# A change to a kernel

A Trainium2 kernel in Tile. Each change is traced through the code before it is run; then its result is given, and at the end why.

## The inputs

From the reference program:

~~~python
D_MODEL = 1024
BATCH = 1
SEQ = 256
DEPTH = 2
GRID_W = 64
CTX_LEN = 256
ATT_HEADS = 8
ATT_KV_HEADS = 2
ATT_HEAD_DIM = 64
ATT_GROUP = ATT_HEADS // ATT_KV_HEADS
WINDOW = 128
ATT_BLOCK = 128
ATT_SPAN = ATT_BLOCK + 2 * WINDOW
ROPE_THETA = 10000.0
ML_HEADS = 4
ML_QK_DIM = 64
ML_V_DIM = 128
ML_CHUNK = 64
ML_CONV = 5
GATE_CAP = 15.0
ATT_WIDTH = ATT_HEADS * ATT_HEAD_DIM
ATT_KV_WIDTH = ATT_KV_HEADS * ATT_HEAD_DIM
ML_QK_WIDTH = ML_HEADS * ML_QK_DIM
ML_WIDTH = ML_HEADS * ML_V_DIM
ML_GATES = 4 * ML_HEADS
MIX_WIDTH = ATT_WIDTH + ML_WIDTH
SPLIT_SIZES = (ATT_WIDTH, ATT_KV_WIDTH, ATT_KV_WIDTH, ML_QK_WIDTH, ML_QK_WIDTH, ML_WIDTH, ML_WIDTH, ML_GATES)
IN_WIDTH = ATT_WIDTH + 2 * ATT_KV_WIDTH + 2 * ML_QK_WIDTH + 2 * ML_WIDTH + ML_GATES
FFN_DIM = 2816
N_EXPERTS = 8
TOP_K = 2
EPS = 1e-6
HEAD_DIM = 64
N_MIX_HEADS = D_MODEL // HEAD_DIM
CONV_WIDTH = D_MODEL // 4
CONV_GROUPS = CONV_WIDTH // HEAD_DIM
RET_HEADS = (N_MIX_HEADS - CONV_GROUPS) // 2
def setup_inputs(seed=0):
    out = dict(first_inputs(seed))
    for name, value in second_inputs(seed + 1).items():
        if name != "x":
            out[name + "_2"] = value
    return out
def setup_inputs(seed=0):
    import zlib
    import numpy as np
    out = dict(_drawn_inputs(seed))
    spreads = {}
    factors = {'norm1_g': 3.488,
     'norm2_g': 3.143,
     'conv_b': 7.092,
     'attn_sink': 8.0,
     'g_att': 5.706,
     'g_ml': 7.583,
     'b_router': 8.0,
     'rel_bias_2': 5.198}
    for name, (base, spread) in spreads.items():
        noise = np.random.default_rng([zlib.crc32(name.encode()), seed]).standard_normal(out[name].shape)
        drawn = base * np.exp(spread * noise) if base else spread * noise
        out[name] = jnp.asarray(drawn.astype(out[name].dtype))
    for name, factor in factors.items():
        out[name] = (out[name] * factor).astype(out[name].dtype)
    return out
~~~

## The kernel

This version passes the check below. Parts that the changes do not touch are left out, as marked.

~~~python
from contextlib import ExitStack, contextmanager
import numpy as np
import concourse.bass as bass
import concourse.tile as tile
from concourse import mybir
from concourse.bass import ds
from concourse._compat import with_exitstack
F32 = mybir.dt.float32
F32R = mybir.dt.float32r
BF = mybir.dt.bfloat16
I32 = mybir.dt.int32
U32 = mybir.dt.uint32
AF = mybir.ActivationFunctionType
ALU = mybir.AluOpType
AX = mybir.AxisListType.X
PSUM = bass.MemoryType.PSUM
D = 1024
KC = 8
S = 256
T = 512
FF = 2816
NFC = FF // 128
# ... lines 23 to 32 stand in the diff
            ("ln1_g_2", 16), ("ln1_b_2", 16), ("ln2_g_2", 16), ("ln2_b_2", 16),
            ("conv_w_2", 12), ("ffn_conv_w_2", 132)]
VEC = {}
_o = 0
for _n, _r in VEC_ROWS:
    VEC[_n] = _o
    _o += _r
NV = _o
CBLOB = {}
_o = 0
for _n, _w in [("ident", 128), ("UO", 256), ("OL", 256), ("MF", 256), ("MB", 256), ("rope_p", 128),
               ("rope_c", 256), ("rope_s", 256), ("iota", 128)]:
    CBLOB[_n] = (_o, _w)
    _o += _w
# ... lines 47 to 55 left out
def constants():
# ... lines 57 to 71 left out
    P = np.zeros((128, 128), f)
    for m in range(128):
        b, d = divmod(m, 32)
        if d < 16:
            P[b * 32 + d + 16, m] = -1
        else:
            P[b * 32 + d - 16, m] = 1
    put("rope_p", P)
# ... lines 80 to 93 left out
    P = np.zeros((128, 128), f)
    for m in range(128):
        b, d = divmod(m, 64)
        if d < 32:
            P[b * 64 + d + 32, m] = -1
        else:
            P[b * 64 + d - 32, m] = 1
    put2("rot_p", P)
# ... lines 102 to 128 left out
def piece_list(name):
    if name == "w_mod":
        return [(0, 8, [(c * 256, 256)]) for c in range(24)]
    if name == "w_in":
# ... lines 133 to 136 left out
    if name in ("w_out", "w_out_2"):
# ... lines 138 to 140 left out
    if name == "ffn_w2":
        return [(k0, n, [(c * 256, 256)]) for k0, n in ((0, 8), (8, 8), (16, 6)) for c in range(4)]
    if name == "exp_w13":
        return [(k0, 4, [(c * 256, 256), (FF + c * 256, 256)]) for c in range(11) for k0 in (0, 4)]
# ... lines 145 to 158 left out
    if name == "w_down_2":
        return [(k0, n, [(c * 256, 256)]) for c in range(4) for k0, n in ((0, 8), (8, 8), (16, 6))]
    raise KeyError(name)
def piece_offsets(name):
    out, o = [], 0
    for k0, n, cols in piece_list(name):
        w = n * sum(c[1] for c in cols)
        out.append((o, n, w // n))
        o += 128 * w
    return out, o
def lay(name, w):
    parts = []
    for k0, n, cols in piece_list(name):
        rows = w[k0 * 128:(k0 + n) * 128].reshape(n, 128, -1)
        p = np.concatenate([rows[:, :, c:c + m] for c, m in cols], 2) if len(cols) > 1 else \
            rows[:, :, cols[0][0]:cols[0][0] + cols[0][1]]
# ... lines 175 to 187 stand in the diff
    dram = ctx.enter_context(tc.tile_pool(name="dr", bufs=1, space=bass.MemoryType.DRAM))
    NB = {"A": 2, "S": 3, "T": 2, "P": 1}
    turn = [0]
    def bank(tag="A"):
        return ps.tile([128, 512], F32, name="bk" + tag, tag=tag, bufs=NB[tag])
    def bank2():
        turn[0] += 1
        return bank("ASS"[turn[0] % 3])
    xT = cst.tile([128, KC, T], F32, name="xT")
    vec = cst.tile([128, NV], F32, name="vec")
    cb = cst.tile([128, NCB], F32, name="cb")
    nc.scalar.dma_start(vec, A["vecs"])
    nc.scalar.dma_start(cb[:, :NC1], A["consts"][:, :NC1])
    def C(n, lo=0, hi=None):
        o, w = CBLOB[n]
        return cb[:, o + lo:o + (w if hi is None else hi)]
    def vcol(n, j, k=1):
        return vec[:, VEC[n] + j:VEC[n] + j + k]
    ident = C("ident")
    ones = C("UO", 128)
# ... lines 208 to 215 stand in the diff
        which = 1 if kind == "raw" else 2
        turn = seq[kind] % sum(r[which] for r in rings)
        seq[kind] += 1
        for r in rings:
            if turn < r[which]:
                return r[0].tile([128, 2048 if kind == "raw" else 1024], dt, name=kind, tag=kind, bufs=r[which])
            turn -= r[which]
    def load(name, i, layer=None):
        offs, tot = piece_offsets(name)
        o, n, w = offs[i]
        src = A[name]
        raw = slot("raw", F32)
        base = o + (layer or 0) * tot
        nc.sync.dma_start(raw[:, :n * w], bass.AP(tensor=src.tensor, offset=src.offset + base,
# ... lines 230 to 253 left out
    def mm3(o, wh, wl, xh, xl, start, stop):
        PE.matmul(o, wh, xh, start=start, stop=False)
        PE.matmul(o, wh, xl, start=False, stop=False)
        PE.matmul(o, wl, xh, start=False, stop=stop)
    def mm3t(o, th, tl, wh, wl, start, stop):
        PE.matmul(o, th, wh, start=start, stop=False)
        PE.matmul(o, th, wl, start=False, stop=False)
        PE.matmul(o, tl, wh, start=False, stop=stop)
    def hilo(hi, lo, src, scale=None):
# ... lines 263 to 292 left out
    def mod_piece(l, i, whole=False, prompt=True):
        got = []
        def products():
            p = bank()
            if whole:
                raw, n, w = got
                for kc in range(KC):
                    PE.matmul(p[0:2, :256], condT[:, :, kc], raw[:, kc * w:(kc + 1) * w], start=kc == 0, stop=kc == KC - 1)
                m, sm = 2, ident[0:2, 0:2]
            else:
                wh, wl = got
                for kc in range(KC):
                    PE.matmul(p[0:4, :256], cond4[:, kc, :], wh[kc], start=kc == 0, stop=False)
                    PE.matmul(p[0:4, :256], cond4[:, kc, :], wl[kc], start=False, stop=kc == KC - 1)
# ... lines 307 to 322 left out
    def fill(n, whole=False, prompt=True):
        for j in range(min(n, len(todo))):
            for f in mod_piece(*todo.pop(0), whole, prompt)[1:]:
                f()
    def mod_scale(l, which, g):
        turn_mods()
        a = cst.tile([128, KC, 2], F32, name=f"A{l}{which}")
# ... lines 330 to 333 left out
    def rstd_of(o, p, eps):
        t = rows("sq", o.shape[-1])
        a = SC.activation(o, p, AF.Abs_reciprocal_sqrt, bias=small[:, eps:eps + 1])
        V.scalar_tensor_tensor(t, p, EPS[eps], o, op0=ALU.add, op1=ALU.mult)
        V.scalar_tensor_tensor(t, t, -0.5, o, op0=ALU.mult, op1=ALU.mult)
        return a, V.scalar_tensor_tensor(o, t, 1.5, o, op0=ALU.add, op1=ALU.mult)
    def early_table(src):
        SC.activation(small[:, 4:5], src[:, 0:1], AF.Abs_reciprocal_sqrt, bias=small[:, 0:1])
# ... lines 342 to 354 left out
    def adaln(N, a=None, b=None, full=None, idle=False):
        xa, seen, P, acc = [], [], [], []
        def chunk(c):
# ... lines 358 to 360 left out
            SC.activation(sq, xT[:, c, :N], AF.Square, scale=1.0 / 32.0)
            if idle:
                if not seen:
                    P.append(bank("T")[:, :N])
                PE.matmul(P[0], ones, sq, start=not seen, stop=len(seen) == KC - 1)
# ... lines 366 to 373 left out
            if len(seen) == KC - 1:
                P.append(bank("T")[:, :N])
                PE.matmul(P[0], ones, acc[0], start=True, stop=False)
            elif len(seen) == KC:
                PE.matmul(P[0], ones, sq, start=False, stop=True)
            for s, h in halves(N) if a is not None else []:
                SC.activation(xa[c][:, h], xT[:, c, h], AF.Copy, scale=a[:, c, s:s + 1])
        def factor():
            r = rows("rstd", N)
            rstd_of(r, P[0], 0)
# ... lines 384 to 400 left out
    def residual(l, c, p, N, j):
        for s in range(N // S):
            V.scalar_tensor_tensor(xT[:, c, s * S:(s + 1) * S], p[:, s * S:(s + 1) * S], mod[l][:, j + c, s:s + 1],
                                   xT[:, c, s * S:(s + 1) * S], op0=ALU.mult, op1=ALU.add)
    def gemm_fm(wh, wl, j, hi, lo, t0, N, p=None, start=True, stop=True, k0=0):
        if p is None:
            p = bank()[:, :N]
        n = len(wh)
        for kc in range(n):
            mm3(p, wh[kc][:, j * 128:(j + 1) * 128], wl[kc][:, j * 128:(j + 1) * 128],
                hi[k0 + kc][:, t0:t0 + N], lo[k0 + kc][:, t0:t0 + N], start and kc == 0, stop and kc == n - 1)
        return p
# ... lines 413 to 435 left out
    def token_mixing(l, last, hi, lo, after):
        NX = S if last else T
        mx = cur["b"]
        if True:
# ... lines 440 to 442 left out
            GP.dma_start(bg, bass.AP(tensor=A["b_gates"].tensor, offset=A["b_gates"].offset + 16 * l, ap=[[0, 128], [1, 16]]))
            snk = mx.tile([128, 8], F32, name="snk")
            GP.dma_start(snk, bass.AP(tensor=A["attn_sink"].tensor, offset=A["attn_sink"].offset + 8 * l, ap=[[0, 128], [1, 8]]))
            vm = mx.tile([128, 4, 4, 129], F32, name="vm")
            V.memset(vm[:, :, :, 128:129], 1.0)
            cin = [mx.tile([128, 2, 260], F32, name=f"cin{i}") for i in range(2)]
            for t in cin:
                V.memset(t[:, :, 0:2], 0.0)
                V.memset(t[:, :, 258:260], 0.0)
            qk = big("qk", (4, 2, S), F32)
            att = big("att", (4, 512), F32)
            hml = big("hml", (4, 512), F32)
            Kt = big("Kt")
            K1 = [Kt[:, g, :] for g in range(2)]
# ... lines 457 to 463 stand in the diff
            w = pieces(0, 1)
            pv = [bank(t)[:, :328] for t in "SSSP"]
            for kc in range(KC):
                for t in range(4):
                    mm3t(pv[t], hi[kc][:, t * 128:(t + 1) * 128], lo[kc][:, t * 128:(t + 1) * 128],
                         w[0][kc], w[1][kc], kc == 0, kc == KC - 1)
            for t in range(4):
                SC.copy(vtok[:, t, :], pv[t][:, :128])
                V.tensor_add(gsm[:, t, :], pv[t][:, 128:144], bg)
                SC.copy(vm[:, t, 0, 0:128], pv[t][:, 144:272])
                SC.copy(vm[:, t, 1, 0:56], pv[t][:, 272:328])
            IG = mx.tile([128, 4, 2, 4], F32, name="IG")
            LF = mx.tile([128, 4, 2, 4], F32, name="LF")
            AC = mx.tile([128, 4, 2, 4], F32, name="AC")
# ... lines 478 to 530 left out
            def mlstm_head(st, h):
# ... lines 532 to 567 left out
                def sums():
                    for t in range(2):
# ... lines 570 to 588 left out
                        hh = hml[:, 2 * st + t, h * 128:(h + 1) * 128]
# ... lines 590 to 598 left out
            def attend(g, qt, st):
                NK = 512 if st == 0 else 256
                k0 = 0 if st == 0 else 256
# ... lines 602 to 606 left out
                def unit(t, i):
                    hold = {}
                    u = 4 * t + i
                    def scores():
                        sp = bank("S")
                        q = qt[:, i, st * 256 + t * 128:st * 256 + t * 128 + 128]
                        PE.matmul(sp[:, :NK], q, K1[g][:, k0:k0 + NK], start=True, stop=False)
                        PE.matmul(sp[:, :NK], q, K2[g][:, k0:k0 + NK], start=False, stop=st == 1)
# ... lines 615 to 620 left out
                        P = hold["P"] = t2k("P")
                        SC.activation(P[:, :NK], sp[:, :NK], AF.Exp, bias=nm[:, u:u + 1], accum_out=den[:, u:u + 1])
                    def turned():
                        pt = bank("T")
                        for k in range(nk):
                            PE.transpose(pt[:, k * 128:(k + 1) * 128], hold["P"][:, k * 128:(k + 1) * 128], ident)
                        PT = hold["PT"] = t2k("PT")
                        (SC.copy if g or i % 2 else V.tensor_copy)(PT[:, :NK], pt[:, :NK])
                    def sums():
                        if not po:
                            po.append(bank("P"))
                        for k in range(nk):
                            PE.matmul(po[0][:, u * 64:(u + 1) * 64], hold["PT"][:, k * 128:(k + 1) * 128],
                                      vtok[:, (k0 // 128) + k, g * 64:(g + 1) * 64], start=k == 0, stop=k == nk - 1)
# ... lines 635 to 642 left out
                        for t in range(2):
                            V.tensor_mul(att[:, 2 * st + t, g * 256:(g + 1) * 256].rearrange("p (i e) -> p i e", e=64),
# ... lines 645 to 648 left out
            def values(t, w):
                p = bank()[:, :328]
                for kc in range(KC):
                    mm3t(p, hi[kc][:, t * 128:(t + 1) * 128], lo[kc][:, t * 128:(t + 1) * 128],
                         w[0][kc], w[1][kc], kc == 0, kc == KC - 1)
                SC.copy(vm[:, t, 1, 56:128], p[:, :72])
                SC.copy(vm[:, t, 2:4, 0:128], p[:, 72:].rearrange("p (h d) -> p h d", d=128))
            def queries(qt, j, w):
                p = gemm_fm(*w, j, hi, lo, 0, NX)
# ... lines 658 to 666 left out
            def out_gates(i, j, w):
                p = gemm_fm(*w, j, hi, lo, 0, NX)
# ... lines 669 to 678 left out
            def state():
                ktk = bank()
                for c in range(2):
                    for t in range(2):
                        PE.transpose(ktk[:, t * 256 + c * 128:t * 256 + c * 128 + 128], qk[:, 2 + c, 1, t * 128:(t + 1) * 128], ident)
                kw = [t2k("kw").rearrange("p (t e) -> p t e", t=2) for _ in range(2)]
                for d in range(2):
                    for t in range(2):
                        V.tensor_mul(kw[d][:, t, :].rearrange("p (h e) -> p h e", h=4),
                                     ktk[:, t * 256:(t + 1) * 256].rearrange("p (h e) -> p h e", h=4),
                                     WK[:, t, 4 * d:4 * d + 4][:, :, None].to_broadcast([128, 4, 64]))
                for c in range(2):
                    p = bank("T")
                    for s in range(2):
                        h = 2 * c + s
                        for d in range(2):
                            for t in range(2):
# ... lines 696 to 702 stand in the diff
            wh, wl = piece("w_in", 5, l)
            p = gemm_fm(wh, wl, 0, hi, lo, 0, T)
            kf = t2k("kf")
            SC.copy(kf, p)
            rope(kf[:, :S], kf[:, :S])
            for g in range(2):
                b = slice(64 * g, 64 * g + 64)
                o = slice(64 - 64 * g, 128 - 64 * g)
                SC.copy(K1[g][b, :], kf[b, :])
                V.tensor_sub(K2[g][b, :], kf[b, :], K1[g][b, :].bitcast(F32))
                SC.copy(K1[g][o, :], kf[b, :])
                V.tensor_sub(K2[g][o, :], kf[b, :], K1[g][b, :].bitcast(F32))
            def job(ids, fs, cost):
# ... lines 716 to 722 stand in the diff
                f()
            w = pieces(7)
            for j in range(2):
                conv_chunk(j, gemm_fm(*w, j, hi, lo, 0, NX), (0,) if last else (0, 1))
            gates()
            units = [u for st in sts for u in attend(0, Q[0], st)]
            jv = job((2, 3), [lambda w, t=t: values(t, w) for t in range(4)], 1.4)
            Q[1] = big("qst")
            jq = job((8,), [lambda w, j=j: queries(Q[1], j, w) for j in range(2)], NX // 256)
            mods = [mod_piece(*todo.pop(0)) for _ in range(FE[l])]
            run(units, [jv] + mods[0:3] + [jq] + mods[3:6])
            mods = mods[6:]
            mh, ml = act_pair()
            def finish(st, ml_part):
                tt = slice(2 * st, 2 * st + 2)
                cols = slice(st * S, st * S + S)
                def norms():
                    if not ml_part:
                        for t in range(2 * st, 2 * st + 2):
                            jk = t2k("jka")
                            SC.activation(jk, att[:, t, :], AF.Square, scale=float(512 ** -0.5), accum_out=ssa[:, t:t + 1])
                    x = ssm if ml_part else ssa
                    SC.activation(x[:, tt], x[:, tt], AF.Sqrt, bias=eps6)
                    V.reciprocal(x[:, tt], x[:, tt])
                    for t in range(2 * st, 2 * st + 2):
                        if not ml_part:
                            V.tensor_scalar(att[:, t, :], att[:, t, :], ssa[:, t:t + 1], None, op0=ALU.mult)
                        else:
                            V.tensor_mul(hml[:, t, :].rearrange("p (h d) -> p h d", h=4),
                                         hml[:, t, :].rearrange("p (h d) -> p h d", h=4),
                                         ssm[:, t, :][:, :, None].to_broadcast([128, 4, 128]))
                def turn(c):
                    p = bank("T")
                    for t in range(2):
                        src = att if c < 4 else hml
                        PE.transpose(p[:, t * 128:(t + 1) * 128], src[:, 2 * st + t, (c % 4) * 128:(c % 4 + 1) * 128], ident)
                    if c < 4:
                        z, g = p[:, :S], vcol("g_att", 4 * l + c)
                    else:
                        z, g = t1k("zz"), gh[:, 4 * l + c - 4:4 * l + c - 3]
                        V.scalar_tensor_tensor(z, om[:, c - 4, cols], 1.0, p[:, :S], op0=ALU.add, op1=ALU.mult)
                    SC.activation(mh[c][:, cols], z, AF.Copy, scale=g)
# ... lines 765 to 771 stand in the diff
            units, early, late = [], [], []
            for i, st in enumerate(sts):
                for k in range(8):
                    units += uh[4 * i + k:4 * i + k + 1] if k < 4 else []
                    units += ua[8 * i + k:8 * i + k + 1]
                    if k == 1:
                        units += early
                    if k == 3:
                        units += late
                    if k == 5 and st == 0:
                        units += finish(0, True)
                early, late = finish(st, True), finish(st, False)
# ... lines 784 to 797 stand in the diff
            P = [bank2()[:, :NX] for _ in range(2 * n)]
            for k in (4, 0):
                for c in range(2 * n):
                    wh, wl = w[c // 2]
                    gemm_fm(wh[k:k + 4], wl[k:k + 4], c % 2, mh, ml, 0, NX, P[c], k == 4, k == 0, k)
                    if k == 0:
                        residual(l, 2 * i + c, P[c], NX, 16)
                        after(2 * i + c)
# ... lines 806 to 812 stand in the diff
        for i in (0, 4):
            prefetch("w_mod", i, 0)
        prefetch("w_in", 0, 0)
        chunk, factor, _ = adaln(T)
        for c in range(KC):
            chunk(c)
        r = factor()
        xn = big8("xn")
        hi, lo = act_pair()
# ... lines 822 to 829 stand in the diff
                    split["w_in", i, 0] = piece("w_in", i, 0, room)
            for c in (2 * q, 2 * q + 1):
                V.tensor_mul(xn[c], xT[:, c, :], r)
            cc = slice(2 * q, 2 * q + 2)
            gv = vcol("norm1_g", 2 * q, 2)[:, :, None].to_broadcast([128, 2, 2])
            V.scalar_tensor_tensor(a[:, cc, :], mod[0][:, 8 + 2 * q:10 + 2 * q, :], 1.0, gv, op0=ALU.add, op1=ALU.mult)
            for c in (2 * q, 2 * q + 1):
                h = t2k("h")
                for s, k in halves(T):
                    if c < HA:
                        SC.activation(hi[c][:, k], xn[c][:, k], AF.Identity, scale=a[:, c, s:s + 1], bias=b[:, c, s:s + 1])
                    V.tensor_scalar(h[:, k], xn[c][:, k], a[:, c, s:s + 1], b[:, c, s:s + 1], op0=ALU.mult, op1=ALU.add)
                if c >= HA:
                    SC.copy(hi[c], h)
                V.tensor_sub(lo[c], h, hi[c].bitcast(F32))
        nc.sync.dma_start(cb[:, NC1:], A["consts"][:, NC1:])
        nxt = []
        def after(c):
            if not nxt:
# ... lines 849 to 858 stand in the diff
            G = []
            for i in range(k0 // 2, (k0 + n) // 2):
                w = [piece("ffn_w1", i), piece("ffn_w3", i)]
                if i == 0:
                    P4 = [bank2() for _ in range(4)]
                    for kc in range(KC):
                        for m in range(4):
                            wh, wl = w[m // 2]
                            gemm_fm(wh[kc:kc + 1], wl[kc:kc + 1], m % 2, hi, lo, 0, T, P4[m], kc == 0, kc == KC - 1, kc)
                sl = []
                for j in range(2):
                    p = P4[j] if i == 0 else gemm_fm(*w[0], j, hi, lo, 0, T, bank2())
                    s = t2k("sil")
                    SC.activation(s, p, AF.Silu)
                    sl.append(s)
                g = big("G")
                for j in range(2):
                    p = P4[2 + j] if i == 0 else gemm_fm(*w[1], j, hi, lo, 0, T, bank2())
                    V.tensor_mul(sl[j], sl[j], p)
                    hilo(g[:, 2 * j, :], g[:, 2 * j + 1, :], sl[j])
                    G.append((g[:, 2 * j, :], g[:, 2 * j + 1, :]))
                fill(FD[i], False, False)
            if k0 == 16:
                nxt = adaln(T, *mod_scale(1, 1, "norm1_g"))
            for c in range(4):
                wh, wl = piece("ffn_w2", (0 if k0 == 0 else 4 if k0 == 8 else 8) + c)
                for j in range(2):
                    p = bank2()
                    for kc in range(n):
                        mm3(p, wh[kc][:, j * 128:(j + 1) * 128], wl[kc][:, j * 128:(j + 1) * 128],
                            G[kc][0], G[kc][1], kc == 0, kc == n - 1)
# ... lines 890 to 899 stand in the diff
        def after(c):
            if not nxt:
# ... lines 902 to 911 stand in the diff
        cmb = mp.tile([128, 2, 8], F32, name="cmb")
        sel8 = mp.tile([128, 2, 8], F32, name="sel8")
        rank = mp.tile([128, 2, 8], F32, name="rank")
        cmax = mp.tile([1, 1], I32, name="cmax")
        ring2 = mpx.enter_context(tc.tile_pool(name="ring2", bufs=1))
        rings.append((ring2,) + R2)
        rp = mp
        h32 = accY = xT[:, :, S:]
        wr = rp.tile([128, KC, 8], F32, name="wr")
        br = rp.tile([8, 1], F32, name="br")
        GP.dma_start(wr, A["w_router"].rearrange("(k p) e -> p k e", p=128))
        GP.dma_start(br, bass.AP(tensor=A["b_router"].tensor, offset=A["b_router"].offset, ap=[[1, 8], [1, 1]]))
        for i in range(NPRE):
            prefetch("exp_w13", i, 0)
# ... lines 926 to 929 left out
        for i in range(NS):
# ... lines 931 to 953 left out
        V.tensor_sub(rank, p[:, :16].rearrange("p (t e) -> p t e", t=2), sel8)
# ... lines 955 to 963 left out
        def choice():
# ... lines 965 to 971 left out
            for t in range(2):
                V.tensor_scalar(o1[:, t, :], o1[:, t, :], w2[:, t, 0:1], None, op0=ALU.mult)
                V.scalar_tensor_tensor(cmb[:, t, :], o2[:, t, :], w2[:, t, 1:2], o1[:, t, :], op0=ALU.mult, op1=ALU.add)
# ... lines 975 to 981 left out
        def gather(e):
            O = mp.tile([128, 2, 2, 128], F32R, name="O", bufs=1)
            for j in range(2):
                for t in range(2):
                    made[0] = V.tensor_scalar(O[:, t, j, :], C("iota"), rank[:, t, e + j:e + j + 1], sel8[:, t, e + j:e + j + 1],
# ... lines 987 to 997 left out
        def scatter(e, yh, yl, OT):
            for q in range(4):
# ... lines 1000 to 1005 left out
                ay = accY[:, 2 * q:2 * q + 2, :]
                pa = p.rearrange("p (a b) -> p a b", a=2)
                if e == 0:
                    SC.copy(ay, pa)
                elif e < 7:
                    V.tensor_add(ay, ay, pa)
                for d in range(2 if e == 7 else 0):
                    given(2 * q + d, pa[:, d, :])
                    nxt[0](2 * q + d)
        def given(c, y):
            V.scalar_tensor_tensor(xT[:, c, :S], y, mod[1][:, 40 + c, 0:1], xT[:, c, :S], op0=ALU.mult, op1=ALU.add)
        last, made = [None], [None]
        nx, back = gather(0), None
        with tc.issue_after(last[0].ins):
            choice()
# ... lines 1021 to 1030 stand in the diff
            for t in range(2):
                PE.matmul(p[:, 0:1], O[:, t, j, :].bitcast(F32), cmb[:, t, e:e + 1], start=t == 0, stop=t == 1)
            ws = mp.tile([128, 1], F32, name="ws", bufs=2)
            V.tensor_copy(ws, p[:, 0:1])
            p = bank("T")
            for t in range(2):
                PE.transpose(p[:, t * 128:(t + 1) * 128], O[:, t, j, :].bitcast(F32), ident)
            OT = mp.tile([128, S], F32R, name="OT", bufs=2)
            SC.copy(OT, p[:, :S])
            GT = []
            for i in range(11):
                p = bank()
                for k in range(2):
                    wh, wl = piece("exp_w13", 2 * i + k, e)
                    for kc in range(4):
                        mm3t(p, hg[0][:, 4 * k + kc, j, :], hg[1][:, 4 * k + kc, j, :], wh[kc], wl[kc],
                             k == 0 and kc == 0, k == 1 and kc == 3)
# ... lines 1048 to 1058 left out
                if i == ISC and back:
# ... lines 1060 to 1063 left out
            for i in range(11):
                if i == IGA and e == 1:
                    for k in range(i, i + NPRE):
                        prefetch("exp_w2", k, e)
                    nmax = nc.values_load(cmax[0:1, 0:1], min_val=0, max_val=256)
                    with tc.If(nmax > 128):
                        with tc.For_i(0, 8, 1) as ev:
                            overflow(tc, mp, bank, A, ev, rank, sel8, cmb, htk, accY, C, ident)
                if i == IGA and j == 1 and e < 7:
                    nx = gather(e + 1)
                if i == IGA and e == 7:
                    for c in range(KC):
                        given(c, accY[:, c, :])
                wh, wl = piece("exp_w2", i, e)
                for c in range(2):
                    gh_, gl_ = GT[i][0][:, c * 128:(c + 1) * 128], GT[i][1][:, c * 128:(c + 1) * 128]
                    for q in range(2):
                        mm3t(yb[q], gh_, gl_, wh[c][:, q * 512:(q + 1) * 512], wl[c][:, q * 512:(q + 1) * 512],
                             i == 0 and c == 0, i == 10 and c == 1)
            yh = mp.tile([128, D], F32R, name="yh")
            yl = mp.tile([128, D], F32R, name="yl")
            w = 512 if e < 7 else 256
            for q in range(0, D, w):
                sl, y = slice(q, q + w), yb[q // 512][:, q % 512:q % 512 + w]
                SC.activation(yh[:, sl], y, AF.Copy, scale=ws)
# ... lines 1089 to 1102 stand in the diff
    bias = b2.tile([128, 6, 384], F32, name="bias")
    cur.update(b=b2, w=b2, nb=4, n2=6, n1=NT1)
    def C2(n):
        o, w = CBLOB2[n]
        return cb2[:, o:o + w]
    def pair8():
        hi = b2.tile([128, KC, S], F32R, name="ph", tag="ph", bufs=2)
        lo = b2.tile([128, KC, S], F32R, name="pl", tag="pl", bufs=2)
        return [hi[:, c, :] for c in range(KC)], [lo[:, c, :] for c in range(KC)]
    X = [xT[:, c, :S] for c in range(KC)]
    hi, lo = pair8()
    r = nxt[1]()
# ... lines 1115 to 1121 stand in the diff
        GP.dma_start(rbt[0:32, :], A["rel_bias_2"])
        hk = b2.tile([128, 6, 256], F32, name="hk")
        def rows_of():
            p = bank("T")
            PE.matmul(p[0:6, :384], rbt, C2("buck")[0:33, :], start=True, stop=True)
            u = b2.tile([6, 384], F32, name="u")
            V.tensor_copy(u, p[0:6, :384])
            ud = dram.tile([6, 384], F32, name="ud")
            nc.sync.dma_start(ud, u)
            nc.sync.dma_start(hk, bass.AP(tensor=ud.tensor, offset=ud.offset, ap=[[1, 128], [384, 6], [1, 256]]))
        def spread(h):
            p = bank("T")
            PE.matmul(p[:, :256], C2("anti"), hk[:, h, :], start=True, stop=True)
            V.tensor_copy(bias[:, h, 128:384], p[:, :256])
            SC.copy(bias[:, h, 0:128], p[:, 128:256])
        return rows_of, spread
    def layernorm(l, which, final=False):
        g, b = f"ln{which}_g_2", f"ln{which}_b_2"
        sh = b2.tile([128, S], F32, name="lnsh")
        s12 = b2.tile([128, 2 * S], F32, name="lns")
        pp = []
        def squares(c):
            SC.activation(xT[:, c, S:], X[c], AF.Square, scale=1.0 / 32.0)
        def chunk(c, p):
# ... lines 1146 to 1150 left out
            if c == 2:
# ... lines 1152 to 1162 left out
                V.tensor_add(s12, xT[:, 0, :], xT[:, 1, :])
# ... lines 1164 to 1166 left out
            if c < KC - 2:
                V.tensor_add(s12, s12, xT[:, c, :])
# ... lines 1169 to 1175 left out
            PE.matmul(pp[0][:, S:2 * S], ones, xT[:, c, S:], start=False, stop=c == KC - 1)
        def rest():
# ... lines 1178 to 1183 left out
            for c in range(NZ):
                V.tensor_sub(X[c], X[c], mu)
            anchor[:] = rstd_of(r, v, 1)
            with tc.issue_after(anchor[1].ins):
                for c in range(KC):
                    if c >= NZ:
                        V.tensor_sub(X[c], X[c], mu)
                    z = xT[:, c, S:]
# ... lines 1192 to 1201 left out
                    elif c % 2:
                        nc.sync.dma_start(out[:, c - 1:c + 1, :], xT[:, c - 1:c + 1, :S])
            return hi, lo
        return chunk, rest
    def mixer(l, hi, lo, after):
        with tc.tile_pool(name=f"hm{l}", bufs=1, reuse_waits="tile") as mx:
# ... lines 1208 to 1210 left out
            def tok(P2, t3, w, k, t):
                for kc in k:
                    mm3t(P2[t], hi[kc][:, t * 128:(t + 1) * 128], lo[kc][:, t * 128:(t + 1) * 128],
                         w[0][kc], w[1][kc], kc == 0, kc == KC - 1)
                if kc == KC - 1:
# ... lines 1216 to 1228 left out
            def gemm(f):
                P = []
                def step(w, j):
                    if j == 0:
                        P.append(bank())
                    p = gemm_fm(*w, j, hi, lo, 0, S, P[0][:, j * S:(j + 1) * S])
# ... lines 1235 to 1260 left out
            def silu2(k0):
                def f(j, p):
                    SC.activation(rg[:, k0 + j, :], p, AF.Tanh, scale=0.5)
                    V.scalar_tensor_tensor(rg[:, k0 + j, :], rg[:, k0 + j, :], 1.0, p, op0=ALU.add, op1=ALU.mult)
# ... lines 1265 to 1278 left out
            def pair_bank(h):
                if h % 2 == 0:
                    po[0] = bank("P")
# ... lines 1282 to 1287 left out
            def retention(h):
# ... lines 1289 to 1297 left out
                def sums():
# ... lines 1299 to 1311 left out
                    SC.activation(st[:, 1, :], st[:, 1, :], AF.Sqrt, bias=small[:, 3:4], scale=4.0)
# ... lines 1313 to 1317 left out
            def moba(h):
                c, b = h // 2, slice(64 * (h % 2), 64 * (h % 2) + 64)
                hold = {}
                def scores():
# ... lines 1322 to 1330 left out
                    P = hold["P"] = t2k("P")
# ... lines 1332 to 1334 left out
                    for t, (c0, c1) in enumerate(((0, 128), (128, 384))):
                        SC.activation(P[:, c0:c1], z[:, c0:c1], AF.Exp, bias=m[:, t:t + 1],
                                      accum_out=den[0][:, t, h % 2:h % 2 + 1])
                def turned():
                    pt = bank("T")
                    for k in range(3):
                        PE.transpose(pt[:, k * 128:(k + 1) * 128], hold["P"][:, k * 128:(k + 1) * 128], ident)
# ... lines 1342 to 1366 left out
            P2 = [bank2()[:, :384] for _ in range(2)]
            for kc in range(KC):
                for t in range(2):
                    tok(P2, rv, w, (kc,), t)
            qk = [rotated(((qr, 0), (qr, 1))), rotated(((qr, 2), (kr, 0))), rotated(((kr, 1), (kr, 2)))]
            for i in range(2):
                for f in job(4 + i, qk[i])[1:]:
                    f()
            w2 = []
            PV = []
            def tok_step(k, t):
                if not PV:
                    PV.extend(bank()[:, :384] for _ in range(2))
                tok(PV, mv, w2, k, t)
# ... lines 1381 to 1398 stand in the diff
                for k0, k1 in ((0, 4), (6, 8), (4, 6)) if i == 0 else ((0, 4), (4, 8)):
                    for c in range(2 * n):
                        wh, wl = w[c // 2]
                        last = k0 == 4
                        gemm_fm(wh[k0:k1], wl[k0:k1], c % 2, mh, ml, 0, S, P[c], k0 == 0, last, k0)
                        if last:
                            after(2 * i + c, P[c])
                    if i == 0 and k0 == 0:
                        turn(ym, 2)
    def conv_ffn(l, hi, lo, after):
        with tc.tile_pool(name=f"cf{l}", bufs=1, reuse_waits="tile") as fp:
            ca = [fp.tile([128, 2, S + 2], F32, name=f"ca{i}") for i in range(2)]
            for t in ca:
                V.memset(t[:, :, 0:2], 0.0)
            F = []
            fh8, fl8 = pair8()
            for i in range(11):
                w = [piece("w_up_2", 2 * i, l)]
                if i == 0:
# ... lines 1418 to 1428 stand in the diff
                    for j in range(2):
                        gemm_fm(*w[0], j, hi, lo, 0, S, P[j])
                a = ca[i % 2]
                if i:
                    SC.copy(a[:, :, 2:], p.rearrange("p (j t) -> p j t", j=2))
                for j in range(0 if i else 2):
                    SC.copy(a[:, j, 2:], P[j])
                y = t2k("fy")
                for j in range(2):
                    w_ = lambda k: vcol("ffn_conv_w_2", 66 * l + 22 * k + 2 * i + j)
                    yj = y[:, j * S:(j + 1) * S]
                    V.tensor_scalar(yj, a[:, j, 0:S], w_(0), None, op0=ALU.mult)
                    for k in (1, 2):
                        V.scalar_tensor_tensor(yj, a[:, j, k:k + S], w_(k), yj, op0=ALU.mult, op1=ALU.add)
                SC.activation(y, y, AF.Gelu)
                if i:
                    w.append(piece("w_up_2", 2 * i + 1, l))
                    p = bank()
                    for j in range(2):
                        gemm_fm(*w[1], j, hi, lo, 0, S, p[:, j * S:(j + 1) * S])
                    V.tensor_mul(y, y, p)
                for j in range(0 if i else 2):
                    V.tensor_mul(y[:, j * S:(j + 1) * S], y[:, j * S:(j + 1) * S], P[2 + j])
# ... lines 1452 to 1458 left out
                    fh, fl = [[t[:, j, :] for j in range(2)] for t in (fh, fl)]
                F.append((fh, fl))
            for c in range(4):
                P2 = [bank2()[:, :S] for _ in range(2)]
                for q in range(3):
                    wh, wl = piece("w_down_2", 3 * c + q, l)
                    n = len(wh)
                    for j in range(2):
                        for kc in range(n):
                            k = 8 * q + kc
                            mm3(P2[j], wh[kc][:, j * 128:(j + 1) * 128], wl[kc][:, j * 128:(j + 1) * 128],
                                F[k // 2][0][k % 2], F[k // 2][1][k % 2], k == 0, k == NFC - 1)
                        if q == 2:
                            after(2 * c + j, P2[j])
# ... lines 1473 to 1490 stand in the diff
    e1 = ds(ev, 1)
    def tile_of(tag, shape, bufs=1):
        return mp.tile([128] + list(shape), F32, name="o" + tag, tag=tag, bufs=bufs)
    col = tile_of("ocol", (2, 3))
    for t in range(2):
        V.tensor_copy(col[:, t, 0:1], rank[:, t, e1])
        V.tensor_copy(col[:, t, 1:2], sel8[:, t, e1])
        V.tensor_copy(col[:, t, 2:3], cmb[:, t, e1])
        V.tensor_scalar(col[:, t, 0:1], col[:, t, 0:1], -128.0, None, op0=ALU.add)
    O4 = tile_of("O", (4, 128))
    O = O4[:, 0:2, :]
    for t in range(2):
        V.tensor_scalar(O[:, t, :], C("iota"), col[:, t, 0:1], col[:, t, 1:2], op0=ALU.is_equal, op1=ALU.mult)
# ... lines 1504 to 1523 left out
    def load(name, i):
# ... lines 1525 to 1527 left out
        src = A[name].rearrange("(e r) -> e r", r=tot)
# ... lines 1529 to 1533 left out
    for i in range(11):
        pp = bank()
        for k in range(2):
            w = load("exp_w13", 2 * i + k)
            for kc in range(4):
                PE.matmul(pp, hg[:, 4 * k + kc, :], w[:, kc, :], start=k == 0 and kc == 0, stop=k == 1 and kc == 3)
# ... lines 1540 to 1556 left out
    for d in range(KC):
        p = bank("T")
        PE.matmul(p[:, :S], y[:, d * 128:(d + 1) * 128], OT, start=True, stop=True)
        V.tensor_add(accY[:, d, :], accY[:, d, :], p[:, :S])
_IN = ["vecs", "consts", "consts2", "xT", "b_gates", "attn_sink", "b_router", "w_router", "rel_bias_2",
       "w_mod", "w_in", "w_out", "ffn_w1", "ffn_w3", "ffn_w2", "exp_w13", "exp_w2",
       "w_in_2", "w_out_2", "w_up_2", "w_down_2"]
def arrays_of(inputs):
# ... lines 1565 to 1568 left out
    xc = np.concatenate([f["x"][0], f["ctx"][0]], 0)
    a["xT"] = np.ascontiguousarray(xc.reshape(T, KC, 128).transpose(2, 1, 0))
# ... lines 1571 to 1573 left out
    for n in ("w_mod", "w_in", "w_out", "w_in_2", "w_out_2", "w_up_2", "w_down_2"):
# ... lines 1575 to 1580 left out
def kernel(**inputs):
# ... lines 1582 to 1590 left out
    with tile.TileContext(nc) as tc:
        tile_kernel(tc, aps, o)
# ... lines 1593 to 1595 left out
~~~

## The check

Each version is built for the chip and then run in the instruction-level simulator with its race detector on. The run must end, and the outputs must be finite and agree with the reference within bounds. A version can fail by a data race, a semaphore race, a deadlock, NaN or inf, wrong values, a read of memory that it has not written, or a refusal by the build. The simulator fills memory that was never written with NaN and refuses most reads of bytes that still belong to an earlier tile. Tile gives a tile its slot at its first write; tiles of one tag take their slots in the order in which the code first writes them, while other ready work may be reordered; a deadlock over slots is found when the kernel is built. The race detector takes semaphore waits and drains, with what follows from them, as order. Queue order serves between TensorE's matmuls and transposes, except in the row-tile case below; on another engine it does not order a compute instruction's write after an earlier compute instruction's read, whatever the distance. It also counts as data races, when nothing orders them, two engines on one PSUM bank and 32-partition quadrant, reads included; two matmuls from different row tiles of one tiling mode into one bank and quadrant; and two Pool instructions in which different Q7 cores both read or both write the same 16 partitions, the cores being counted from each operand's start partition. A wait on an engine's compute instruction covers its earlier compute instructions. Most reads of SBUF or PSUM bytes last written under another tensor's name are refused, padding included.

## Change 1, to the kernel above

~~~diff
--- before.py
+++ after.py
@@ -23,10 +23,9 @@
 NEG = -1.0e30
 ALPHA = (2.0 * 2) ** 0.25
 EPS = (1e-6, 1e-5)
-NPRE, R2, ISC, IGA = 3+int('42'[0]), (4, 2), 2, 3
+NPRE, R2, ISC, IGA = 7, (4, 2), 2, 3
 HA = 2
-FA = ((0, 0), (0, 0), (0, 0), (0, 0))
-NT1, KG, NZ, NS = 8, 1, 2, 1
+NT1, NZ, NS = 8, 2, 1
 FB, FC, FD, FE = 2, 2, (0, 1, 1, 1, 1, 1, 1, 1, 1, 1, 1), (12, 10)
 VEC_ROWS = [("c", 8), ("c_ctx", 8), ("norm1_g", 16), ("norm2_g", 16), ("final_g", 8), ("b_mod", 96),
             ("conv_w", 40), ("conv_b", 8), ("g_att", 8), ("g_ml", 8),
@@ -175,13 +174,9 @@
         parts.append(p.transpose(1, 0, 2).reshape(-1))
     return np.concatenate(parts)
 @with_exitstack
-def tile_kernel(ctx, tc, A, out, dbg=None, stop=None, mark=lambda s: None):
+def tile_kernel(ctx, tc, A, out):
     nc = tc.nc
     V, SC, PE, GP = nc.vector, nc.scalar, nc.tensor, nc.gpsimd
-    dbg = dbg or {}
-    def dump(name, ap):
-        if name in dbg:
-            nc.sync.dma_start(dbg[name], ap)
     cst = ctx.enter_context(tc.tile_pool(name="cst", bufs=1))
     ring = ctx.enter_context(tc.tile_pool(name="ring", bufs=1))
     ps = ctx.enter_context(tc.tile_pool(name="ps", bufs=1, space=PSUM))
@@ -208,8 +203,7 @@
     small = cst.tile([128, 8], F32, name="small")
     for i, e in enumerate(EPS + (4 * EPS[1],)):
         V.memset(small[:, (0, 1, 3)[i]:(0, 1, 3)[i] + 1], e)
-    V.memset(small[:, 2:3], 1.0)
-    eps6, eps5, one1 = small[:, 0:1], small[:, 1:2], small[:, 2:3]
+    eps6 = small[:, 0:1]
     rings = [(ring, 3, 8)]
     seq = {"raw": 0, "hl": 0}
     def slot(kind, dt):
@@ -457,7 +451,6 @@
             K2 = [Kt[:, 2 + g, :] for g in range(2)]
             def tmpm(tag, w=512, bufs=2, dt=F32):
                 return mx.tile([128, w], dt, name=tag, tag=tag, bufs=bufs)
-            mark(f"mix{l}.w_in")
             def pieces(*ids):
                 ws = [piece("w_in", i, l) for i in ids]
                 return sum((w[0] for w in ws), []), sum((w[1] for w in ws), [])
@@ -696,7 +689,6 @@
                                 PE.matmul(p[64 * s:64 * s + 64, d * 129:(d + 1) * 129], kw[d][:, t, 64 * h:64 * h + 64],
                                           vm[:, 2 + t, h, :], start=t == 0, stop=t == 1)
                     SC.copy(CA[:, c], p[:, :258].rearrange("p (d e) -> p d e", d=2))
-            mark(f"mix{l}.conv")
             w = pieces(4)
             for j in range(2):
                 conv_chunk(2 + j, gemm_fm(*w, j, hi, lo, 0, T), (0, 1))
@@ -716,7 +708,6 @@
                 w = []
                 return [cost, lambda: w.extend(pieces(*ids))] + [lambda f=f: f(w) for f in fs]
             run = runner()
-            mark(f"mix{l}.att0")
             sts = (0,) if last else (1, 0)
             Q = [big("qst"), None]
             for f in job((6,), [lambda w, j=j: queries(Q[0], j, w) for j in range(2)], 2)[1:]:
@@ -765,7 +756,6 @@
                     V.scalar_tensor_tensor(ml[c][:, cols], z, g, mh[c][:, cols].bitcast(F32), op0=ALU.mult, op1=ALU.subtract)
                 c0 = 4 if ml_part else 0
                 return [(norms, None, None)] + [(None, None, lambda c=c: (turn(c), turn(c + 1))) for c in (c0, c0 + 2)]
-            mark(f"mix{l}.att1")
             om = big("om", (4, 512), F32)
             ua = [u for st in sts for u in attend(1, Q[1], st)]
             uh = [mlstm_head(st, h) for st in sts for h in range(4)]
@@ -784,14 +774,10 @@
             jg = [job((9 + i,), [lambda w, j=j, i=i: out_gates(i, j, w) for j in range(2)], NX // 256) for i in range(2)]
             run([(None, None, state)] + units + [(None,) * 3] * 2, jg[:1] + mods[:1] + jg[1:] + mods[1:] +
                 [(2,) + mod_piece(*todo.pop(0), True)[1:] for _ in range(len(todo) if last else 0)])
-            mark(f"mix{l}.fin")
-            dump(f"att{l}", att)
-            dump(f"hml{l}", hml)
             for fs in late:
                 for f in fs:
                     if f:
                         f()
-        mark(f"mix{l}.w_out")
         turn_mods()
         for i, n in ((0, 2), (2, 1), (3, 1)):
             w = [piece("w_out", i + j, l) for j in range(n)]
@@ -806,7 +792,6 @@
     gh = cst.tile([128, 8], F32, name="gh")
     V.tensor_scalar(gh, vcol("g_ml", 0, 8), 0.5, None, op0=ALU.mult)
     todo += [(l, i) for l in range(2) for i in (0, 4, 1, 5, 2, 6, 3, 7) + tuple(range(8, 24))]
-    mark("mix0.ada")
     with phase("main", 10, 5, 3):
         for i in range(4):
             nc.sync.dma_start(xT[:, 2 * i:2 * i + 2, :], A["xT"][:, 2 * i:2 * i + 2, :])
@@ -822,8 +807,7 @@
         a = cst.tile([128, KC, 2], F32, name="A01")
         b = mod[0][:, 0:8, :]
         for q in range(4):
-            for f in FA[q]:
-                fill(1, f)
+            fill(2)
             if q == 0:
                 for i in range(2):
                     room = [big(n).rearrange("p a b -> p (a b)") for n in ("wh", "wl")]
@@ -849,10 +833,6 @@
                 nxt.extend(adaln(T, *mod_scale(0, 2, "norm2_g")))
             nxt[0](c)
         token_mixing(0, False, hi, lo, after)
-        dump("x1", xT)
-        if stop == "mix0":
-            return
-        mark("ffn0")
         fill(FB, True)
         hi, lo = nxt[2]()
         for k0, n in ((0, 8), (8, 8), (16, 6)):
@@ -890,10 +870,6 @@
                     residual(0, 2 * c + j, p, T, 40)
                     if k0 == 16:
                         nxt[0](2 * c + j)
-        dump("x2", xT)
-        if stop == "ffn0":
-            return
-        mark("mix1.ada")
         fill(FC, True)
         hi, lo = nxt[2]()
         nxt = []
@@ -902,10 +878,6 @@
                 nxt.extend(adaln(S, *mod_scale(1, 2, "norm2_g"), xT[:, :, S:]))
             nxt[0](c)
         token_mixing(1, True, hi, lo, after)
-    dump("x3", xT)
-    if stop == "mix1":
-        return
-    mark("moe.route")
     mpx = ExitStack()
     with phase("moe", 0, 3, 0) as mp:
         htk = mp.tile([128, 2, 2, D], F32R, name="htk")
@@ -1021,10 +993,7 @@
         with tc.issue_after(made[0].ins):
             for i in range(NS, NS + 2):
                 split["exp_w13", i, 0] = piece("exp_w13", i, 0)
-        dump("rank", rank)
-        dump("cmb", cmb)
         for e in range(8):
-            mark(f"moe.{e}")
             j = e % 2
             O, hg = nx
             p = bank("T")
@@ -1089,14 +1058,8 @@
                 V.scalar_tensor_tensor(yl[:, sl], y, ws, yh[:, sl].bitcast(F32), op0=ALU.mult, op1=ALU.subtract)
             back = (e, yh, yl, OT)
         scatter(*back)
-        mark("moe.end")
         rings.pop()
         mpx.close()
-        dump("accY", accY)
-    dump("x4", xT)
-    if stop == "moe":
-        return
-    mark("b2.pre")
     b2 = ctx.enter_context(tc.tile_pool(name="b2", bufs=1))
     cb2 = b2.tile([128, NCB2], F32, name="cb2")
     GP.dma_start(cb2, A["consts2"])
@@ -1115,7 +1078,6 @@
     for c in range(KC):
         V.scalar_tensor_tensor(X[c], X[c], vcol("final_g", c), r, op0=ALU.mult, op1=ALU.mult)
         hilo(hi[c], lo[c], X[c])
-    dump("xsb", xT)
     def position_bias():
         rbt = b2.tile([33, 6], F32, name="rbt")
         V.memset(rbt, NEG)
@@ -1381,18 +1343,15 @@
                 flush()
             jt = [1.5, lambda: w2.extend(pieces(2, 3))] + [lambda t=t: tok_step(range(KC), t) for t in range(2)]
             jm = [job(7 + i, plain((((qm, 0), (qm, 1)), ((qm, 2), (km, 0)), ((km, 1), (km, 2)))[i])) for i in range(3)]
-            mark(f"b2.{l}.ret")
             none = (None,) * 3
             units = [(None, None, pb[0]) if l == 0 else none] + [retention(h) for h in range(6)]
             if l == 0:
                 units += [(None, None, lambda h=h: (pb[1](h), pb[1](h + 1))) for h in (0, 2, 4)]
             run(units, [job(6, qk[2]), jt] + jm)
-            mark(f"b2.{l}.moba")
             T = lambda y, c: (None, None, lambda: turn(y, c))
             M = [moba(h) for h in range(6)]
             units = M[:3] + [T(yt, 0)] + M[3:4] + [T(yt, 1)] + M[4:5] + [T(ym, 0), T(yt, 2), T(ym, 1)] + M[5:] + [none] * 2
             run(units, [job(10, silu2(0)), job(11, silu2(2), 1), job(12, conv_c), job(13, conv_h), job(14, conv_b)])
-            mark(f"b2.{l}.w_out")
             for i, n in ((0, 2), (2, 1), (3, 1)):
                 w = [piece("w_out_2", i + j, l) for j in range(n)]
                 P = [bank2()[:, :S] for _ in range(2 * n)]
@@ -1418,11 +1377,10 @@
                     with tc.issue_after(anchor[0].ins), tc.issue_after(anchor[1].ins):
                         w.append(piece("w_up_2", 1, l))
                     P = [bank2()[:, :S] for _ in range(4)]
-                    for k0 in range(0, KC, KG):
+                    for kc in range(KC):
                         for m in (0, 1, 2, 3):
                             wh, wl = w[m // 2]
-                            for kc in range(k0, k0 + KG):
-                                gemm_fm(wh[kc:kc + 1], wl[kc:kc + 1], m % 2, hi, lo, 0, S, P[m], kc == 0, kc == KC - 1, kc)
+                            gemm_fm(wh[kc:kc + 1], wl[kc:kc + 1], m % 2, hi, lo, 0, S, P[m], kc == 0, kc == KC - 1, kc)
                 else:
                     p = bank()
                     P = [p[:, :S], p[:, S:]]
@@ -1473,18 +1431,12 @@
     anchor = []
     pb = position_bias()
     for l in range(2):
-        mark(f"b2.{l}.w_in")
         n1 = layernorm(l, 1)
         mixer(l, hi, lo, n1[0])
-        mark(f"b2.{l}.ln1")
         hi, lo = n1[1]()
-        dump(f"ln1{l}", xT)
-        mark(f"b2.{l}.ffn")
         n2 = layernorm(l, 2, l == 1)
         conv_ffn(l, hi, lo, n2[0])
-        mark(f"b2.{l}.ln2")
         hi, lo = n2[1]()
-        dump(f"ln2{l}", xT)
 def overflow(tc, mp, bank, A, ev, rank, sel8, cmb, htk, accY, C, ident):
     nc = tc.nc
     V, SC, PE = nc.vector, nc.scalar, nc.tensor
~~~

### Trace

1. Hunks in order.
- Constants: `NPRE` becomes the literal 7; `FA` and `KG` are removed; `NT1, NZ, NS = 8, 2, 1`.
- `tile_kernel` loses `dbg`, `stop`, `mark` and the helper `dump`.
- `V.memset(small[:, 2:3], 1.0)` is removed, with the names `eps5` and `one1`. This touches SBUF tile `small`, column 2.
- In `token_mixing`, the `mark` calls and the dumps of `att` and `hml` are removed; `mark("mix0.ada")` follows.
- In the first adaln loop, `for f in FA[q]: fill(1, f)` becomes `fill(2)`. This touches `todo`, PSUM tag "A" and the `mod` tiles.
- The dumps, marks and `stop` returns after mix0, ffn0, mix1, moe and in b2 are removed.
- In `conv_ffn`, the `k0`/`KG` loop pair becomes one `kc` loop over the four `bank2()` tiles `P`.
- The final b2 loop loses its marks and dumps.

2. Constants. `3+int('42'[0])` is 3 + 4 = 7, so `NPRE` keeps its value. `for i in range(NPRE): prefetch("exp_w13", i, 0)` runs i = 0 to 6 as before. With `IGA` = 3, `range(i, i + NPRE)` is 3 to 9. The old tuple `NT1, KG, NZ, NS = 8, 1, 2, 1` gave NT1 = 8, NZ = 2, NS = 1, and the new one gives the same three. `cur.update(..., n1=NT1)` still sizes its tag at 8 slots.

3. Do `FA` or `KG` survive somewhere? Apart from their removed definitions, in the printed lines `FA` appears only in the replaced `for f in FA[q]`, and `KG` only in the two replaced range lines. A leftover use would stop the build with a name error. No printed line of the new version holds either name.

4. Signature. The caller is `tile_kernel(tc, aps, o)`: three positional arguments after the `ctx` that `with_exitstack` supplies, which match `(ctx, tc, A, out)`. In the old version this call left `dbg = None`, `stop = None` and `mark` as a lambda that does nothing. `dbg = dbg or {}` was empty, so `if name in dbg` was false on every call and `nc.sync.dma_start(dbg[name], ap)` was never traced. Each `if stop == ...` was false. The removed blocks therefore issued no instruction and no DMA, and no wait or semaphore increment leaves with them. The argument expressions, such as `dump("accY", accY)`, only named existing access patterns.

5. Leftover `mark`, `dump`, `stop`. The printed lines show none: `stop=` there is only the matmul keyword or a parameter of `mm3`, `mm3t` and `gemm_fm`. The diff removes these calls from line 460 to the end of `tile_kernel`, in every phase.

6. The removed memset is the one instruction that really goes. Who writes `small` now? The loop runs over `EPS + (4 * EPS[1],)` = (1e-6, 1e-5, 4e-5), i = 0, 1, 2, and writes columns 0, 1 and 3. `early_table` writes column 4. Column 2 now has no printed writer. Does anything read it?
- `rstd_of` reads `small[:, eps:eps + 1]`. It is called as `rstd_of(r, P[0], 0)` and `rstd_of(r, v, 1)`. It also indexes `EPS[eps]`, a tuple of two, so `eps` can only be 0 or 1: columns 0 and 1, both written.
- `early_table` reads `small[:, 0:1]`.
- `finish` uses `bias=eps6`, column 0, and `eps6` is still defined.
- `retention` uses `bias=small[:, 3:4]`, written on trip i = 2.
No printed line reads `small[:, 2:3]` or the whole tile, and none names `one1` or `eps5`. Parts of `gates`, `mlstm_head` and the router are left out.

7. Neighbours of that memset on VectorE. It followed three memsets of other columns of the same tile. Readers of columns 0, 1 and 3 depend on those three writes, which Tile tracks from the accesses themselves. The slot of `small` is given at the first write, `small[:, 0:1]`, which remains. Shape `[128, 8]` is unchanged, so pool `cst` keeps its size.

8. `fill(2)` against two calls of `fill(1, 0)`. `fill(n, whole=False, prompt=True)` runs `for j in range(min(n, len(todo)))`, and each trip pops one entry and runs `mod_piece(*todo.pop(0), whole, prompt)[1:]` to the end. Old: `FA[q]` = (0, 0), so two calls, each with n = 1, whole = 0, prompt = True. New: one call, n = 2, whole = False, prompt = True. `todo` receives 2 × 24 = 48 entries, so `min` does not cut. By hand: q = 0 pops (0,0), (0,4); q = 1 pops (0,1), (0,5); q = 2 pops (0,2), (0,6); q = 3 pops (0,3), (0,7). Both forms give this order.

9. Could `whole = 0` and `whole = False` differ? The printed test is `if whole:`, false for both, so the `else` arm with `cond4` and `p[0:4, :256]` runs in a `bank()` of tag "A", two slots. The function's other users, such as `fill(FD[i], False, False)`, hand it `False` directly, and `0 == False` holds in Python. Each piece still finishes its functions before the next is popped, so the "A" slots and the `raw`/`hl` counters in `seq` advance identically.

10. The reads after the fill. Trip q reads `mod[0][:, 8 + 2 * q:10 + 2 * q, :]` and `b[:, c, ...]` for c = 2q, 2q + 1. Pieces are 256 columns, two chunks each: piece q covers chunks 2q and 2q + 1, and piece 4 + q covers 8 + 2q and 9 + 2q. Trip 0 needs pieces 0 and 4, trip 3 needs 3 and 7, exactly what step 8 pops. Remaining count: 48 − 8 = 40, then FE[0] = 12, FB = 2, sum of FD = 10, FC = 2, FE[1] = 10 leave 4 for the `len(todo) if last` tail. That budget is untouched.

11. The `conv_ffn` loop. Old with KG = 1: `k0` runs 0 to 7, `m` runs 0 to 3, and `range(k0, k0 + 1)` yields kc = k0 only. New: `kc` 0 to 7 outside, `m` inside. First trip: kc = 0, start true, `mm3` sets `start` on its first matmul only, once per `P[m]`. Trip kc = 4: neither flag. Last trip kc = 7: `stop` on the third matmul. The Trainium skill's page "PSUM — Partial Sum Buffer" warns that a second group's first matmul in the same bank and quadrant clears the written-bits of an open group. Here `P = [bank2()[:, :S] for _ in range(4)]` takes four separate `[128, 512]` fp32 tiles, one bank each, so the four interleaved groups cannot clear each other. The 96 matmuls come out in the same order as before. Does later code need `k0`? The printed rest of `conv_ffn` uses `i`, `j`, `k`, `c`, `q`, `kc`; the `k0` of `gemm_fm` is its own parameter, fed by the last argument `kc`.

12. Weighing. Steps 2, 4, 8 and 11 show the traced instruction stream unchanged apart from one removed memset. The riskiest altered access is column 2 of `small`, now unwritten; the printed readers are closed by `EPS[eps]` limiting `eps` to 0 or 1, by `bias=eps6` and by `bias=small[:, 3:4]`. No printed line yields a fault. The residual risk is a removed name used in left-out lines, which would be a build refusal. The version is expected to pass.

Verdict before the run: it passes the check (chance of passing: 94 in 100).

### Result

The version passed the check.

## Why change 1 passed

A near version read memory that it had not written, or went out of bounds:

~~~text
RuntimeError: Attempt to read data for sbuf tensor mod0_82 (id: 13) accessed memory that's uninitialized
~~~

From that version to this one:

~~~diff
--- before.py
+++ after.py
@@ -808,4 +808,5 @@
         b = mod[0][:, 0:8, :]
         for q in range(4):
+            fill(2)
             if q == 0:
                 for i in range(2):
~~~

The place most open to breakage was the first adaln loop, where `for f in FA[q]: fill(1, f)` became `fill(2)`. The rule comes from the code: in this loop `fill` is the only printed call that pops `todo` and runs `mod_piece`, so it must run before trip q reads `mod[0]`. Trip q reads `mod[0][:, 8 + 2 * q:10 + 2 * q, :]` and `b[:, c, s:s + 1]` for c = 2q, 2q + 1, with `b = mod[0][:, 0:8, :]`. `todo` starts `(0, 4, 1, 5, 2, 6, 3, 7)`, so `fill(2)` pops pieces q and 4 + q. At 256 columns, two chunks each, these cover exactly those chunks. `FA[q]` was (0, 0), so the old form popped the same two.

The near version lacks only `fill(2)`. No printed call pops a piece before the loop, so nothing has written `mod[0]` at trip 0. The message names `mod0_82` as uninitialized. It names no instruction; the reader is likely the `V.scalar_tensor_tensor` into `a[:, cc, :]`, the first printed read of `mod[0]`. The lines that store into `mod` are left out.

The other edits were idle: `dbg` was empty, `stop` was None, `KG` was 1, and column 2 of `small` has no printed reader. A run on a chip: not run.

The trace in hindsight. Steps 8 and 10 decided it: same pops, same order, each piece ahead of its read, the write whose absence the near version's message shows. One clause of step 9 is false: of the other printed calls only `fill(FD[i], False, False)` passes `False` for `whole`, while `fill(FB, True)` and `fill(FC, True)` pass `True`; the step's conclusion does not depend on it. Steps 3, 5 and 6 rested on left-out lines holding no `FA`, `KG`, `mark`, `dump`, `eps5` or `one1` and no read of `small[:, 2:3]`; the pass settles these for the build and the simulator. Steps 9 and 10 rested on the left-out tail of `mod_piece` for the treatment of `whole` and for the piece-to-chunk map, and step 10's budget assumed no pop of `todo` in left-out lines.

To carry over. When a clean-up folds a table-driven loop such as `for f in FA[q]: fill(1, f)` into one call, list what each trip pops from the work queue and match it to what the same trip reads. A call that looks like optional background filling can be the producer of the tile read a few lines later.
